# Hybrid attention and RWKV layer with convolutional feed-forward, in three token blocks

A Trainium2 kernel in Tile, and a series of changes to it. Each change is traced through the code, then its result is given.

The kernel runs three blocks of 704 tokens, each cut into halves of 384 and 320 columns. `unit` loads a weight by DMA and splits it into a rounded F32R part and a remainder in one of two `wp` slots, and `mm3` multiplies the parts in three matmuls per step into a `psd` bank. While those matmuls are issued, `tick` advances generators for attention, the chunk preparation and the recurrence; `chain` solves 64-token chunks one after another in `psc` banks and carries the state in `self.S`. ScalarE and VectorE empty the PSUM banks, and DMAs pass intermediate results through DRAM tiles. Semaphores follow from the recorded reads and writes of each tile, and a slot is handed on when every access to the earlier tile is done.

## The inputs

The reference program's inputs, by name, type and shape:

~~~text
x_prompt: float32 [1, 2048, 1024]
x_sample: float32 [8, 8, 1024]
cache_win_k: float32 [1, 8, 128, 2, 64]
cache_win_v: float32 [1, 8, 128, 2, 64]
state_shift: float32 [1, 8, 1792]
state_wkv: float32 [1, 8, 8, 64, 64]
state_ffn_conv: float32 [1, 8, 2, 2816]
norm_attn: float32 [1, 1024]
w_in: float32 [1, 1024, 4608]
b_gate: float32 [1, 2048]
attn_sinks: float32 [1, 8]
mu_shift: float32 [1, 1792]
w0: float32 [1, 512]
w_lora_up: float32 [1, 64, 512]
a0: float32 [1, 512]
a_lora_up: float32 [1, 64, 512]
g_lora_up: float32 [1, 128, 512]
k_k: float32 [1, 512]
k_a: float32 [1, 512]
r_k: float32 [1, 8, 64]
lnx_w: float32 [1, 512]
lnx_b: float32 [1, 512]
w_branch_attn: float32 [1, 512, 1024]
w_branch_rwkv: float32 [1, 512, 1024]
w_out: float32 [1, 1024, 1024]
norm_ffn: float32 [1, 1024]
w_ffn_in: float32 [1, 1024, 5632]
ffn_conv_w: float32 [1, 3, 2816]
ffn_conv_b: float32 [1, 2816]
w_ffn_out: float32 [1, 2816, 1024]
norm_final: float32 [1024]
~~~

## The kernel

This version passes the check below. Parts that the changes do not touch are left out, as marked.

~~~python
import math
from collections import deque
from contextlib import ExitStack
import numpy as np
import concourse.bass as bass
import concourse.tile as tile
from concourse import mybir
F32 = mybir.dt.float32
F32R = mybir.dt.float32r
I32 = mybir.dt.int32
ACT = mybir.ActivationFunctionType
ALU = mybir.AluOpType
AX = mybir.AxisListType
P = 128
TP, TS = 2048, 64
TT = TP + TS
T = 704
NB = 3
HALF = ((0, 384), (384, 320))
KT = 8
FF = 22
GRP = ((0, 4), (4, 4), (8, 4), (12, 4), (16, 4), (20, 2))
C = 64
TICKS = (0, 3, 6)
LAG = tuple((j, h) for j in range(6) for h in range(2)) + ((6, 0), (7, 0), (6, 1), (7, 1))
LAM = math.exp(-0.5)
EPS = 1e-6
LNX = 64e-5
NEG = -1e30
PAR = {}
# ... lines 31 to 36 left out
NPAR = _n
CST = {}
# ... lines 39 to 43 left out
NCST = _n
def constants():
    c = np.zeros((P, NCST), np.float32)
    def put(name, a):
        o, w = CST[name]
        c[:, o:o + w] = a
# ... lines 50 to 74 left out
def sample_masks():
    i = np.arange(P)
    out = np.full((P, 2, 192), NEG, np.float32)
    k = np.arange(64)
    tok = i % 8
    for e in range(2):
        b = 4 * e + i // 32
        out[:, e, :128] = np.where(np.arange(128)[None, :] >= tok[:, None], 0.0, NEG)
        ok = (k[None, :] // 8 == b[:, None]) & (k[None, :] % 8 <= tok[:, None])
        out[:, e, 128:] = np.where(ok, 0.0, NEG)
    return out
class Kernel:
    def __init__(self, tc, i, o, es):
        self.tc, self.nc, self.i, self.o, self.es = tc, tc.nc, i, o, es
        pool = lambda name, bufs, **k: es.enter_context(self.pool(name, bufs, **k))
        self.cp = pool("cst", 1)
        self.dp = pool("dram", 1, space=bass.MemoryType.DRAM)
        self.sp = pool("small", 2)
        self.tp = pool("tmp", 3)
        self.wr = pool("wraw", 2)
        self.wp = pool("wsplit", 2)
        self.kp_ = pool("keep", 2)
        self.pb = {k: pool("ps" + k, n, space=bass.MemoryType.PSUM) for k, n in (("d", 3), ("r", 3), ("c", 2))}
        self.nw, self.ahead = 0, {}
        self.streams = {}
    def pool(self, name, bufs=1, **k):
        if "space" not in k:
            k["reuse_waits"] = "tile"
        return self.tc.tile_pool(name=name, bufs=bufs, **k)
    def bank(self, k="r"):
        return self.pb[k].tile([P, 512], F32, tag="ps" + k, name="ps" + k)
    def dbank(self):
        return self.bank("d")
    def tmp(self, name="t"):
        return self.tp.tile([P, 384], F32, tag="t", name=name)
    def ntmp(self, name):
        return self.tp.tile([P, 384], F32, tag="n", name=name, bufs=2)
    def small(self, w, tag):
        return self.sp.tile([P, w], F32, tag=tag, name=tag)
    def par(self, name, k=0, n=1):
        o = PAR[name][0]
        return self.pt[:, o + k:o + k + n]
    def cst(self, name):
        o, w = CST[name]
        return self.ct[:, o:o + w]
    def load_cst(self, pool, name):
        o, w = CST[name]
        t = pool.tile([P, w], F32, name=name)
        self.nc.sync.dma_start(t, self.i["cst"][:, o:o + w])
        return t
    def setup(self):
        nc, cp, dp = self.nc, self.cp, self.dp
        self.cr = {}
        for name in ("cj", "blk"):
            self.cr[name] = cp.tile([P, CST[name][1]], F32R, name=f"{name}r")
            nc.gpsimd.tensor_copy(self.cr[name], self.cst(name))
        der = cp.tile([P, 64], F32, name="der")
        used = [0]
        def derived(name, src, w, s, a):
            t = der[:, used[0]:used[0] + w]
            used[0] += w
            nc.vector.tensor_scalar(t, self.par(src, 0, w), s, a, op0=ALU.mult, op1=ALU.add)
            return t
# ... lines 138 to 145 left out
        self.halo = cp.tile([P, 14], F32, name="halo")
        nc.vector.memset(self.halo, 0.0)
        self.chalo = cp.tile([P, FF, 2], F32, name="chalo")
        nc.vector.memset(self.chalo, 0.0)
        self.S = [cp.tile([P, 4, 64], F32, name=f"S{k}") for k in range(2)]
        nc.vector.memset(self.S[0], 0.0)
        self.sx = 0
        d = lambda name, shape: dp.tile(shape, F32, name=name)
# ... lines 154 to 168 left out
    def push(self, stream, *gens):
        self.streams.setdefault(stream, deque()).extend([g, 0] for g in gens)
    def tick(self):
        for q in self.streams.values():
            if q:
                if q[0][1] > 0:
                    q[0][1] -= 1
                    continue
                try:
                    q[0][1] = next(q[0][0]) or 0
                except StopIteration:
                    q.popleft()
    def drain(self, *names):
        while any(self.streams.get(n) for n in names):
            for n in names:
                q = self.streams.get(n)
                if q:
                    try:
                        next(q[0][0])
                    except StopIteration:
                        q.popleft()
    def unit(self, src, w=None):
        nc = self.nc
        if w is None:
            w = self.wp.tile([P, 2, 1024], F32R, tag="wp", name="wp")
        raw = self.wr.tile([P, 1024], F32, tag="wr", name="wr")
        self.load = nc.sync.dma_start(raw, src).ins
        nc.scalar.copy(w[:, 0], raw)
        eng = nc.gpsimd if self.nw % 3 else nc.vector
        self.nw += 1
        eng.tensor_tensor(w[:, 1], raw, w[:, 0].bitcast(F32), op=ALU.subtract)
        return w
    def split(self, hi, lo, src, eng=None):
        self.nc.scalar.copy(hi, src)
        (eng or self.nc.vector).tensor_tensor(lo, src, hi.bitcast(F32), op=ALU.subtract)
    def mm3(self, ps, w, act, c0, n, k0=0, nk=8, wk0=None, start=True, stop=True):
        nc = self.nc
        for k in range(nk):
            if (k0 + k) % 8 in TICKS:
                self.tick()
            wk = (k0 + k) if wk0 is None else wk0 + k
            for j, (a, b) in enumerate(((0, 0), (0, 1), (1, 0))):
                nc.tensor.matmul(ps[:, :n], w[:, a, wk * 128:(wk + 1) * 128], act[:, k0 + k, b, c0:c0 + n],
                                 start=(start and k == 0 and j == 0), stop=(stop and k == nk - 1 and j == 2))
    def parts(self, pool, src, n, bufs=1):
        t = pool.tile([P, 2, 384], F32R, tag="parts", name="parts", bufs=bufs)
        self.split(t[:, 0, :n], t[:, 1, :n], src, self.nc.gpsimd)
        return t
    def spread(self, name, pool, src, n, pk):
        t = self.parts(pool, src, n)
        ps = self.bank(pk)
        for u in range(2):
            self.nc.tensor.matmul(ps[:, :n], self.cr[name], t[:, u, :n], start=(u == 0), stop=(u == 1))
        return ps
    def rsqrt(self, m, n, k):
        nc = self.nc
        y = self.small(n, "nwy" + k)
        t = self.small(n, "nwt" + k)
        nc.vector.tensor_scalar(y.bitcast(I32), m.bitcast(I32), 1, None, op0=ALU.logical_shift_right)
        nc.vector.tensor_scalar(y.bitcast(I32), y.bitcast(I32), -1, 0x5F3759DF, op0=ALU.mult, op1=ALU.add)
        for _ in range(3):
            nc.vector.scalar_tensor_tensor(t, y, -0.5, y, op0=ALU.mult, op1=ALU.mult)
            nc.vector.tensor_tensor(t, t, m, op=ALU.mult)
            nc.vector.scalar_tensor_tensor(y, t, 1.5, y, op0=ALU.add, op1=ALU.mult)
        return y
    def squares(self, acc, x, k, n):
        nc = self.nc
        for u in range(2):
            self.square(acc[:, :n], x[:, u], k + u, n, nc.vector)
    def square(self, acc, x, k, n, eng):
        if k == 0:
            self.nc.scalar.activation(acc, x, ACT.Square)
            return
        sq = self.ntmp("sq")
        self.nc.scalar.activation(sq[:, :n], x, ACT.Square)
        eng.tensor_tensor(acc, acc, sq[:, :n], op=ALU.add)
    def scaled(self, h, k, c0, n, x, par):
        hi, lo = h[:, k, 0, c0:c0 + n], h[:, k, 1, c0:c0 + n]
        self.nc.scalar.activation(hi, x, ACT.Identity, scale=self.par(par, k))
        self.nc.vector.scalar_tensor_tensor(lo, x, self.par(par, k), hi.bitcast(F32), op0=ALU.mult, op1=ALU.subtract)
    def sums(self, x, n):
        acc = self.tp.tile([P, 384], F32, tag="acc", name="acc", bufs=2)
        for k in range(0, KT, 2):
            self.squares(acc, x[:, k:k + 2], k, n)
        return acc
    def rowsums(self, acc, n, pk):
        nc = self.nc
        if n < 384:
            nc.gpsimd.memset(acc[:, n:], 1.0)
        ps = self.bank(pk)
        for t in range(3):
            nc.tensor.matmul(ps[:, t:t + 1], acc[:, t * 128:(t + 1) * 128], self.cst("ones"), start=True, stop=True)
        return ps
    def rms(self, ps, pk):
        nc = self.nc
        m = self.small(3, "rmsm")
        nc.vector.tensor_scalar(m, ps[:, :3], 1.0 / 1024, EPS, op0=ALU.mult, op1=ALU.add)
        r = self.rsqrt(m, 3, "d")
        return r[:].unsqueeze(2).to_broadcast([P, 3, 128])
    def normed(self, h, k, c0, n, x, pb):
        nc = self.nc
        t = self.ntmp("h")
        nc.vector.scalar_tensor_tensor(t[:, :n], x, self.par("norm_attn", k), pb[:, :n], op0=ALU.mult, op1=ALU.mult)
        self.split(h[:, k, 0, c0:c0 + n], h[:, k, 1, c0:c0 + n], t[:, :n], nc.gpsimd if k % 2 else nc.vector)
    @staticmethod
    def bigtile(pool, tag):
        return pool.tile([P, KT, 2, T], F32R, tag=tag, name=tag)
    def proj(self, b, j):
        if j in self.ahead:
            return self.ahead.pop(j)()
        w = self.unit(self.i["w_in"][j])
        out = []
        for hf, (c0, n) in enumerate(HALF):
            ps = self.dbank()
            self.mm3(ps, w, self.h, c0, n)
            out.append(ps if b else self.timed(ps, hf))
        return out
    def start(self, hp, xp):
        nc = self.nc
        self.pt = self.cp.tile([P, NPAR], F32, name="pt")
        self.ct = self.cp.tile([P, CST["m65"][0]], F32, name="ct")
        xs = [xp.tile([P, KT, 384], F32, tag="x", name="x") for _ in HALF]
        def load(hf, k, step):
            c0, n = HALF[hf]
            nc.sync.dma_start(xs[hf][:, k:k + step, :n], self.i["xT"][:, k:k + step, c0:c0 + n])
        js = (18, 19)
        load(0, 0, 2)
        nc.sync.dma_start(self.pt, self.i["par"])
        w = [self.unit(self.i["w_in"][js[0]])]
        for k in range(2, KT, 2):
            load(0, k, 2)
        nc.sync.dma_start(self.ct, self.i["cst"][:, :CST["m65"][0]])
        w.append(self.unit(self.i["w_in"][js[1]]))
        load(1, 0, 4)
        load(1, 4, 4)
        self.h = self.bigtile(hp, "h")
        self.rb0 = hp.tile([P, T], F32, name="rb0")
        accs = []
        for x, (c0, n), eng in zip(xs, HALF, (nc.vector, nc.gpsimd)):
            acc = self.tp.tile([P, 384], F32, tag="acc", name="acc", bufs=2)
            accs.append(acc)
            for k in range(KT):
                self.scaled(self.h, k, c0, n, x[:, k, :n], "norm_attn")
                self.square(acc[:, :n], x[:, k, :n], k, n, eng)
        self.setup()
        ps = [[self.dbank() for _ in js], [self.dbank()]]
        rms = lambda hf: self.rms(self.rowsums(accs[hf], HALF[hf][1], "c"), "c")
        def spread(r, hf):
            c0, n = HALF[hf]
            nc.scalar.copy(self.rb0[:, c0:c0 + n], self.turned(r, "c")[:, :n])
        for u in range(2):
            self.mm3(ps[0][u], w[u], self.h, *HALF[0])
# ... lines 321 to 331 left out
    def timed(self, ps, hf):
        c0, n = HALF[hf]
        t = self.tmp("p0")
        self.nc.vector.tensor_tensor(t[:, :n], ps[:, :n], self.rb0[:, c0:c0 + n], op=ALU.mult)
        return t
    def load_h(self, b, hp):
        h = self.bigtile(hp, "h")
        self.push("n", self.load_steps(b, h))
        return h
    def load_steps(self, b, h):
        nc = self.nc
        for c0, n in HALF:
            def pair(k):
                t = self.tp.tile([P, 2, 384], F32, tag="xv", name="xv", bufs=2)[:, :, :n]
                with self.tc.issue_after(self.load):
                    nc.sync.dma_start(t, self.i["xT"][:, k:k + 2, b * T + c0:b * T + c0 + n])
                return t
            acc = self.tp.tile([P, 384], F32, tag="acc", name="acc", bufs=2)
# ... lines 350 to 356 left out
            for k in range(0, KT, 2):
# ... lines 358 to 360 left out
                yield
    def proj_attn(self, b, js):
        nc = self.nc
        last = b + 1 == NB
# ... lines 365 to 398 left out
    def softmax(self, ap, s, nq, nk, sink, nsink, mx):
        nc = self.nc
        nm = ap.tile([P, 4], F32, tag="nm", name="nm")
        nc.vector.scalar_tensor_tensor(nm[:nq], mx[:nq], -0.125, nsink[:nq], op0=ALU.mult, op1=ALU.min)
        rs = ap.tile([P, 4], F32, tag="rs", name="rs")
        es = ap.tile([P, 4], F32, tag="es", name="es")
# ... lines 405 to 413 left out
    def scores(self, ap, s, h, ps, mask, nq, nk, mx):
        self.nc.vector.tensor_tensor_reduce(out=s[:nq, h, :nk], in0=ps, in1=mask, scale=1.0, scalar=NEG,
                                            op0=ALU.add, op1=ALU.max, accum_out=mx[:nq, h:h + 1])
    def attn_prompt(self, b, ap):
# ... lines 418 to 420 left out
        def front(t0):
# ... lines 422 to 425 left out
            q = ap.tile([P, 4, 2, 128], F32, tag="q", name="q")
            k = ap.tile([P, 2, 256], F32, tag="k", name="k")
# ... lines 428 to 433 left out
            v = ap.tile([P, 2, 128], F32, tag="v", name="v", bufs=2)
# ... lines 435 to 437 left out
            q2 = ap.tile([P, 2, 4, 2, 128], F32R, tag="q2", name="q2")
            k2 = ap.tile([P, 2, 256], F32R, tag="k2", name="k2")
# ... lines 440 to 444 left out
        def head(f, g):
            nq, nk, _, mask, q2, k2, _ = f
            s = ap.tile([P, 4, 256], F32, tag="s", name="s", bufs=2)
            mx = ap.tile([P, 4], F32, tag="mx", name="mx")
# ... lines 449 to 463 left out
        for n, (t0, g) in enumerate(items):
# ... lines 465 to 473 left out
            for kh, w, _ in parts:
# ... lines 475 to 478 left out
                pT = ap.tile([P, 4, 128], F32, tag="pT", name="pT", bufs=2)
# ... lines 480 to 492 left out
            ot = ap.tile([P, 2, 128], F32, tag="ot", name="ot")
# ... lines 494 to 496 left out
    def attn_sample(self, ap):
        nc, b = self.nc, NB - 1
        c0 = T - TS
        kc = ap.tile([P, 8, 128], F32, tag="s", name="kc", bufs=2)
        nc.sync.dma_start(kc, self.i["kcT"])
        vc = ap.tile([P, 8, 128], F32, tag="s", name="vc", bufs=2)
        nc.sync.dma_start(vc, self.i["vc"])
        kn = ap.tile([P, 64], F32, tag="ot", name="kn")
        nc.sync.dma_start(kn, self.kd[b][:, 128 + c0:])
        vn = ap.tile([64, P], F32, tag="v", name="vn", bufs=2)
        nc.sync.dma_start(vn, self.vd[b][128 + c0:])
        q4 = ap.tile([P, 4, 64], F32, tag="k", name="q4")
# ... lines 509 to 512 left out
        qs = ap.tile([P, 8, 4, 8], F32, tag="o", name="qs")
        nc.vector.tensor_copy(qs, q4[:].rearrange("p h (b i) -> p b h i", i=8))
        sm = ap.tile([P, 2, 192], F32, tag="pT", name="sm", bufs=2)
        nc.sync.dma_start(sm, self.i["attm"])
        s = ap.tile([P, 4, 192], F32, tag="q2", name="ss")
        mx = ap.tile([P, 4], F32, tag="mx", name="mxs")
# ... lines 519 to 528 left out
        sk = ap.tile([P, 2, 2], F32, tag="sk", name="sk")
        nsk = ap.tile([P, 2, 2], F32, tag="nsk", name="nsk")
# ... lines 531 to 534 left out
        pc = ap.tile([P, 4, 128], F32, tag="pT", name="pc", bufs=2)
        pn = ap.tile([P, 4, 128], F32, tag="pT", name="pn", bufs=2)
# ... lines 537 to 553 left out
        ot = ap.tile([P, 4, 64], F32, tag="o", name="ots")
# ... lines 555 to 560 left out
    def proj_rwkv(self, b, j, pp):
# ... lines 562 to 565 left out
        x = pp.tile([P, T], F32, tag="xs", name="xs", bufs=4)
        mu, mu1 = self.par("mu", j), self.mu1[:, j:j + 1]
        def mix(dst, prev):
            nc.vector.scalar_tensor_tensor(dst, prev, mu, dst, op0=ALU.mult, op1=ALU.add)
# ... lines 570 to 586 left out
    def segs(self, b, hf):
        if b == NB - 1 and hf == 1:
            return ((0, 0, 4, 64), (256, 260, 8, 8)), 332, self.m65s
        n = HALF[hf][1] // 64
        return ((0, 0, n, 64),), 65 * n, self.m65
    @staticmethod
    def pl(t, sg):
        o, _, r, w = sg
        return t[:, o:o + r * w].rearrange("p (r w) -> p r w", w=w)
    @staticmethod
    def v65(t, sg, s):
        _, o, r, w = sg
        return t[:, o:o + r * (w + 1)].rearrange("p (r w) -> p r w", w=w + 1)[:, :, s:s + w]
    @staticmethod
    def chv(t, sg, rows, k):
        o, _, r, w = sg
        if w == 64:
            return t[rows, 0:r, k * 64:(k + 1) * 64]
        return t[rows, 4, k * 64:(k + 1) * 64].rearrange("p (b i) -> p b i", i=8)
    def lora(self, ps, u, p, c0, n):
        o = u * 512 + p * 128
        for v in range(2):
            self.nc.tensor.matmul(ps[:, :n], self.wau[:, v, o:o + 128], self.lor[u][:, c0:c0 + n], start=(v == 0), stop=(v == 1))
    def prep(self, b, p, hf, xk, xv, xr, pp, st):
# ... lines 611 to 615 left out
        t384 = lambda name: pp.tile([P, 384], F32, tag=name, name=name)
        t390 = lambda name: pp.tile([P, 390], F32, tag=name, name=name)
# ... lines 618 to 643 left out
        kb = pp.tile([P, 6, 128], F32, tag="kb", name="kb")
# ... lines 645 to 659 left out
        ar = pp.tile([P, 6, 128], F32, tag="ar", name="ar")
# ... lines 661 to 679 left out
        vt = pp.tile([P, 3, 2, 64], F32, tag="vt", name="vt")
        vf = vt[:].rearrange("p a r v -> p (a r v)")
        full = n // 128
        nc.scalar.copy(vf[:, :full * 128], ps[:, :full * 128])
        if full < 3:
            nc.scalar.copy(vf[:64, 256:], ps[:64, 256:384])
        for u in range(2):
            k = (nch + 1 - u) // 2
            for r_ in range(2):
                nc.sync.dma_start(self.vvd[b][hf][u:nch:2, :, r_, p].rearrange("c t v -> t c v"),
                                  vt[u * 64:(u + 1) * 64, :k, r_])
        for u in range(0, nch, 4):
            yield
            k = min(4, nch - u)
            ps = self.bank()
            for c in range(k):
                nc.tensor.transpose(ps[:, c * 128:(c + 1) * 128], kb[:, u + c], self.cst("ident"))
            kt = pp.tile([P, 4, 128], F32, tag="m", name="kt", bufs=2)
            nc.scalar.copy(kt[:, :k].rearrange("p c j -> p (c j)"), ps[:, :k * 128])
            nc.sync.dma_start(self.kbd[b][hf][u:u + k, :, p].rearrange("c q j -> q c j"), kt[:, :k])
        for u in range(0, nch, 4):
            k = min(4, nch - u)
            for r_ in range(2):
                yield
                rows = slice(r_ * 64, r_ * 64 + 64)
                ps = self.bank()
                for c in range(k):
                    nc.tensor.matmul(ps[:, c * 128:(c + 1) * 128], kb[rows, u + c], ar[rows, u + c], start=True, stop=True)
                m = pp.tile([P, 4, 128], F32, tag="m", name="m", bufs=2)
                kpr = k
                if len(sgs) > 1 and u + k == nch:
                    kpr = k - 1
                    nc.vector.tensor_tensor(m[:, kpr], ps[:, kpr * 128:k * 128], self.masks, op=ALU.mult)
                if kpr:
                    nc.vector.tensor_tensor(m[:, :kpr], ps[:, :kpr * 128].rearrange("p (c j) -> p c j", j=128),
                                            self.cst("maskp").unsqueeze(1).to_broadcast([P, kpr, 128]), op=ALU.mult)
                nc.sync.dma_start(self.md[b][hf][u:u + k, :, p, r_].rearrange("c q j -> q c j"), m[:, :k])
                o = 64 - r_ * 64
                sl = slice(p * nch + u, p * nch + u + k)
                nc.gpsimd.tensor_copy(st["nd"][o:o + 32, sl], m[o:o + 32, :k, 0:32])
                nc.gpsimd.tensor_copy(st["nd"][o + 32:o + 64, sl], m[o + 32:o + 64, :k, 32:64])
                nc.gpsimd.tensor_copy(st["n12"][o:o + 32, sl], m[o:o + 32, :k, 32:64])
    def headsum(self, sq, sel, least, eps, k):
        nc = self.nc
        ps = self.bank(k)
        for t in range(3):
            nc.tensor.matmul(ps[:, 2 * t:2 * t + 2], sq[:, t * 128:(t + 1) * 128], self.cst(sel), start=True, stop=True)
        m = self.small(6, "hsm" + k)
        if eps is None:
            nc.vector.tensor_scalar(m, ps[:, :6], least, None, op0=ALU.max)
        else:
            nc.vector.tensor_scalar(m, ps[:, :6], eps, None, op0=ALU.add)
        r = self.rsqrt(m, 6, k)
        rb = self.sp.tile([P, 3, 128], F32, tag="rb" + k, name="rb", bufs=1)
# ... lines 734 to 736 left out
    def turned(self, rb, k):
        pb = self.bank(k)
        for t in range(3):
            self.nc.tensor.transpose(pb[:, t * 128:(t + 1) * 128], rb[:, t], self.cst("ident"))
        return pb
    def inverse(self, b, hf, ip, st):
# ... lines 743 to 746 left out
        nb = ip.tile([P, 32, 32], F32, tag="nb", name="nb")
        nc.vector.transpose(nb, nd[:].rearrange("p b t -> p t b"))
        qb = ip.tile([P, 32, 32], F32, tag="qb", name="qb")
        nc.gpsimd.memset(qb, 0.0)
        nc.gpsimd.memset(qb[:].rearrange("p t s -> p (t s)")[:, ::33], 1.0)
        for s in range(31):
            k = 31 - s
            t = ip.tile([P, 256], F32, tag="qt", name="qt")
# ... lines 755 to 758 left out
        q = ip.tile([P, 32, 64], F32, tag="qi", name="qinv")
        t1 = ip.tile([P, 32, 32], F32, tag="nb", name="t1")
# ... lines 761 to 767 left out
        g = ip.tile([P, 24, 32], F32, tag="g", name="g")
        yield 18
        for u in range(0, ns, 16):
# ... lines 771 to 783 left out
            for c in range(k):
                for r in range(2):
                    o = 64 - r * 64
                    nc.tensor.matmul(ps[o:o + 32, c * 32:(c + 1) * 32], g[o + 32:o + 64, u + c],
                                     q[o + 32:o + 64, u + c, 32:64], start=True, stop=True)
            for r in range(2):
                rows = slice(64 - r * 64, 96 - r * 64)
                nc.scalar.copy(q[rows, u:u + k, 32:64], ps[rows, :k * 32].rearrange("p (c j) -> p c j", j=32))
        for p in range(4):
            nc.sync.dma_start(self.qqd[b][hf][:nch, :, p].rearrange("c q j -> q c j"), q[:, p * nch:(p + 1) * nch])
    def load_chunk(self, b, hf, c, kp):
        nc = self.nc
        ar = kp.tile([P, 4, 128], F32, tag="car", name="car")
        nc.sync.dma_start(ar, self.ard[b][hf][c])
        m = kp.tile([P, 4, 2, 128], F32, tag="cm", name="cm")
        nc.sync.dma_start(m, self.md[b][hf][c])
        kb = kp.tile([P, 4, 128], F32, tag="ckb", name="ckb")
        nc.sync.dma_start(kb, self.kbd[b][hf][c])
        vu = kp.tile([P, 4, 2, 64], F32, tag="cvu", name="cvu")
        nc.sync.dma_start(vu[0:64, :, 0], self.vvd[b][hf][c][:, 0])
        nc.sync.dma_start(vu[64:128, :, 1], self.vvd[b][hf][c][:, 1])
        q = kp.tile([P, 4, 64], F32, tag="cq", name="cq")
        nc.sync.dma_start(q, self.qqd[b][hf][c])
        return ar, m, kb, vu, q
    HR = tuple((p, r, slice(r * 64, r * 64 + 64), slice(64 - r * 64, 128 - r * 64)) for p in range(4) for r in range(2))
    def solve(self, x_first, m, vu, q, kp):
        nc = self.nc
        ps = self.bank("c")
        for p, r, hr, orow in self.HR:
            out = ps[orow, p * 64:(p + 1) * 64]
            x_first(out, p, r, hr)
            nc.tensor.matmul(out, m[hr, p, r, 0:64], vu[hr, p, r], start=False, stop=True)
        x = kp.tile([P, 256], F32, tag="cx", name="cx")
        nc.vector.tensor_copy(x, ps[:, :256])
        yield 1
        ps = self.bank("c")
        for p, r, hr, orow in self.HR:
            nc.tensor.matmul(ps[orow, p * 64:(p + 1) * 64], q[orow, p], x[orow, p * 64:(p + 1) * 64], start=True, stop=True)
        pv = ps[:, :256].rearrange("p (a v) -> p a v", v=64)
        nc.scalar.copy(vu[64:128, :, 0], pv[64:128])
        nc.vector.tensor_copy(vu[0:64, :, 1], pv[0:64])
        yield 1
    def chain(self, b, hf, kp, y, st):
        nc = self.nc
        for c in range(HALF[hf][1] // 64):
            ar, m, kb, vu, q = self.load_chunk(b, hf, c, kp)
            if c == 0:
                yield 6
            if b == NB - 1 and hf == 1 and c == 4:
                yield from self.chain_sample(ar, m, kb, vu, q, kp, y, st)
                continue
            S, S2 = self.S[self.sx], self.S[1 - self.sx]
            self.sx = 1 - self.sx
            yield from self.solve(lambda out, p, r, hr: nc.tensor.matmul(out, ar[hr, p, 0:64], S[hr, p], start=True, stop=False),
                       m, vu, q, kp)
            ps = self.bank("c")
            for p, r, hr, orow in self.HR:
                nc.tensor.matmul(ps[hr, p * 64:(p + 1) * 64], kb[:, p, hr], vu[:, p, r], start=True, stop=True)
            pv = ps[:, :256].rearrange("p (a v) -> p a v", v=64)
            nc.vector.tensor_tensor(S2, pv, S, op=ALU.add)
            nc.vector.tensor_tensor(S2, S2, st["pc"][:, :, c:c + 1].to_broadcast([P, 4, 64]), op=ALU.mult)
            ps = self.bank("c")
            for p, r, hr, orow in self.HR:
                out = ps[hr, p * 64:(p + 1) * 64]
                nc.tensor.matmul(out, S[hr, p], ar[hr, p, 64:128], start=True, stop=False)
                nc.tensor.matmul(out, vu[:, p, r], m[:, p, r, 64:128], start=False, stop=True)
            nc.scalar.copy(y[:, :, c * 64:(c + 1) * 64], ps[:, :256].rearrange("p (a v) -> p a v", v=64))
            yield 1
    def chain_sample(self, ar, m, kb, vu, q, kp, y, st):
        nc = self.nc
        s0 = kp.tile([P, 8, 4, 64], F32, tag="s0", name="s0", bufs=1)
        nc.sync.dma_start(s0, self.i["s0T"])
        def spread(p, k):
            t = kp.tile([P, 8, 64], F32, tag="arm", name="arm")
            nc.gpsimd.memset(t, 0.0)
            dst = bass.AP(tensor=t.tensor, offset=t[:].offset, ap=[t[:].ap[0], [72, 8], [1, 8]])
            nc.vector.tensor_copy(dst, ar[:, p, k * 64:(k + 1) * 64].rearrange("p (b i) -> p b i", i=8))
            return t
        arm = {}
        def first(out, p, r, hr):
            if r == 0:
                arm[p] = spread(p, 0)
            for e in range(8):
                nc.tensor.matmul(out, arm[p][hr, e], s0[hr, e, p], start=(e == 0), stop=False)
        yield from self.solve(first, m, vu, q, kp)
        ps = self.bank("c")
        for p, r, hr, orow in self.HR:
            if r == 0:
                t = spread(p, 1)
            out = ps[hr, p * 64:(p + 1) * 64]
            for e in range(8):
                nc.tensor.matmul(out, s0[hr, e, p], t[hr, e], start=(e == 0), stop=False)
            nc.tensor.matmul(out, vu[:, p, r], m[:, p, r, 64:128], start=False, stop=True)
        nc.scalar.copy(y[:, :, 256:320], ps[:, :256].rearrange("p (a v) -> p a v", v=64))
        for e in range(8):
            yield
            vm = kp.tile([P, 4, 2, 64], F32, tag="vm", name="vm")
            nc.vector.tensor_scalar(vm, vu, self.cst("bm")[:, e:e + 1], None, op0=ALU.mult)
            ps = self.bank("c")
            for p, r, hr, orow in self.HR:
                nc.tensor.matmul(ps[hr, p * 64:(p + 1) * 64], kb[:, p, hr], vm[:, p, r], start=True, stop=True)
            nc.vector.tensor_tensor(s0[:, e], ps[:, :256].rearrange("p (a v) -> p a v", v=64), s0[:, e], op=ALU.add)
            nc.vector.tensor_tensor(s0[:, e], s0[:, e], st["pcs"][:, :, e:e + 1].to_broadcast([P, 4, 64]), op=ALU.mult)
        nc.sync.dma_start(self.o["wkvs"], s0)
    def groupnorm(self, b, hf, p, y, kp, gup, gs):
        nc = self.nc
        c0, n = HALF[hf]
        t384 = lambda name: kp.tile([P, 384], F32, tag=name, name=name, bufs=1)
        ps = self.spread("cj", kp, y[:, p, :n], n, "c")
        d = t384("gd")
        nc.scalar.copy(d[:, :n], ps[:, :n])
        sq = t384("gsq")
        nc.scalar.activation(sq[:, :n], ps[:, :n], ACT.Square)
        if n < 384:
            nc.gpsimd.memset(sq[:, n:], 1.0)
        yield 5
        rb = self.headsum(sq, "selm", None, LNX, "c")
        yield 5
        r = self.turned(rb, "c")
# ... lines 903 to 906 left out
        nc.gpsimd.tensor_tensor(d[:, :n], d[:, :n], bv[:, :n], op=ALU.add)
        ps = self.bank("c")
        nc.tensor.matmul(ps[:, :n], gup[:, p * 128:(p + 1) * 128], gs[:, :n], start=True, stop=True)
        nc.vector.tensor_tensor(d[:, :n], d[:, :n], ps[:, :n], op=ALU.mult)
        nc.sync.dma_start(self.rd[b][p][:, c0:c0 + n], d[:, :n])
        yield
    def gates(self, b, js):
        nc = self.nc
        for j in js:
            for (c0, n), ps in zip(HALF, self.proj(b, 20 + j)):
                t = self.tmp("g") if b else ps
                nc.scalar.activation(t[:, :n], ps[:, :n], ACT.Tanh, bias=self.bgh[:, j:j + 1], scale=0.5)
                nc.sync.dma_start(self.gd[b][j][:, c0:c0 + n], t[:, :n])
    def merge(self, b, xp, op, msp, mg):
        nc = self.nc
        os_ = self.bigtile(op, "o")
        for k in range(8):
            t = mg.tile([P, T], F32, tag="ol", name="ol", bufs=5)
            with self.tc.high_priority(offset=2000):
                load = nc.sync.dma_start(t, self.od[b][:, k] if k < 4 else self.rd[b][k - 4])
            with self.tc.high_priority(offset=300):
                self.split(os_[:, k, 0], os_[:, k, 1], t)
        ms = self.bigtile(msp, "h")
        for j in range(8):
            w = self.unit(self.i["w_br"][j])
            gt = mg.tile([P, 2, T], F32, tag="gt", name="gt", bufs=2)
            for br in range(2):
                with self.tc.high_priority(offset=300):
                    nc.sync.dma_start(gt[:, br], self.gd[b][8 * br + j])
            for c0, n in HALF:
                m = []
                for br in range(2):
# ... lines 939 to 941 left out
                    nc.vector.scalar_tensor_tensor(t[:, :n], gt[:, br, c0:c0 + n], 1.0, ps[:, :n],
                                                   op0=ALU.add, op1=ALU.mult)
                    m.append(t)
                nc.gpsimd.tensor_tensor(m[0][:, :n], m[0][:, :n], m[1][:, :n], op=ALU.add)
                hi, lo = ms[:, j, 0, c0:c0 + n], ms[:, j, 1, c0:c0 + n]
                nc.scalar.activation(hi, m[0][:, :n], ACT.Copy, scale=0.5)
                nc.vector.scalar_tensor_tensor(lo, m[0][:, :n], 0.5, hi.bitcast(F32), op0=ALU.mult, op1=ALU.subtract)
        x = xp.tile([P, KT, T], F32, tag="x1", name="x1")
        with self.tc.issue_after(load.ins):
            for k in range(0, KT, 4):
                nc.sync.dma_start(x[:, k:k + 4], self.i["xT"][:, k:k + 4, b * T:(b + 1) * T])
        ws = {}
        for j, hf in LAG:
            if j not in ws:
                ws[j] = self.unit(self.i["w_out"][j])
            c0, n = HALF[hf]
            ps = self.dbank()
            self.mm3(ps, ws[j], ms, c0, n)
            xv = x[:, j, c0:c0 + n]
            nc.vector.tensor_tensor(xv, xv, ps[:, :n], op=ALU.add)
        return x
    def ffn(self, b, x, op, mp, ahead, done):
# ... lines 964 to 967 left out
        rb = mp.tile([P, T], F32, name="rb")
        def norms():
            for c0, n in HALF:
                r = self.rms(self.rowsums(self.sums(x[:, :, c0:c0 + n], n), n, "r"), "r")
                yield 1
                pb = self.turned(r, "r")
                nc.scalar.copy(rb[:, c0:c0 + n], pb[:, :n])
        for c0, n in HALF:
            for k in range(KT):
                self.scaled(h2, k, c0, n, x[:, k, c0:c0 + n], "norm_ffn")
        self.push("n", norms())
        for f0, nf in GRP:
            if ahead and f0 == 8:
                ahead()
            ft = mp.tile([P, 4, 2, T], F32R, tag="ff", name="ff")
            for q in range(nf):
                f = f0 + q
                gb = mp.tile([P, 722], F32, tag="gb", name="gb")
                c = mp.tile([P, T], F32, tag="cc", name="cc")
                cw = [self.par("cw", 22 * u + f) for u in range(3)]
                nc.vector.tensor_copy(gb[:, 0:2], self.chalo[:, f])
                if last:
                    sv = gb[:, 642:722].rearrange("p (b i) -> p b i", i=10)
                    nc.vector.tensor_copy(sv[:, :, 0:2], self.cst_s[:, f])
                w = [None, None]
                up = mp.tile([P, T], F32, tag="up", name="up")
                for r, hf in (((0, 0), (1, 0), (0, 1), (1, 1)) if f == 0 else ((0, 0), (0, 1), (1, 0), (1, 1))):
                    if w[r] is None:
                        w[r] = self.unit(self.i["w_fi"][r, f])
                    c0, n = HALF[hf]
                    ps = self.dbank()
                    self.mm3(ps, w[r], h2, c0, n)
# ... lines 1000 to 1004 left out
                    if np_ < n:
                        parts.append((sv[:, :, 2:], lambda t, o: t[:, o + np_:o + n].rearrange("p (b i) -> p b i", i=8)))
                    for dst, view in parts:
                        nc.vector.tensor_tensor(dst, view(ps, 0), view(rb, c0), op=ALU.mult)
# ... lines 1009 to 1020 left out
                for hf, (c0, n) in enumerate(HALF):
                    cv = c[:, c0:c0 + n]
                    nc.vector.tensor_tensor(cv, cv, up[:, c0:c0 + n], op=ALU.mult)
                    self.split(ft[:, q, 0, c0:c0 + n], ft[:, q, 1, c0:c0 + n], cv)
            per = 8 // nf
            order = [(j, h) for j in range(8) for h in range(2)]
            if per == 4:
                order.sort(key=lambda u: u[1])
            ws = {}
            for j, hf in order:
                if j // per not in ws:
                    ws[j // per] = self.unit(self.i["w_fo"][f0 + j // per])
                c0, n = HALF[hf]
                ps = self.dbank()
                self.mm3(ps, ws[j // per], ft, c0, n, nk=nf, wk0=(j % per) * nf)
                xv = x[:, j, c0:c0 + n]
                nc.vector.tensor_tensor(xv, xv, ps[:, :n], op=ALU.add)
                if f0 + nf == FF:
                    done(hf, j)
    def final(self, b, x):
        nc = self.nc
        accs = []
        def done(hf, j):
            c0, n = HALF[hf]
            if j == 0:
                accs.append(self.tp.tile([P, 384], F32, tag="acc", name="acc", bufs=2))
            self.square(accs[hf][:, :n], x[:, j, c0:c0 + n], j, n, nc.gpsimd)
            if j == KT - 1:
                nc.scalar.dma_start(self.xd[b][:, :, c0:c0 + n], x[:, :, c0:c0 + n])
                if hf:
                    self.push("n", self.final_steps(b, accs))
        return done
    def final_steps(self, b, accs):
        nc = self.nc
        yield 12
        for (c0, n), acc in zip(HALF, accs):
# ... lines 1057 to 1059 left out
            for k in range(0, KT, 2):
                xv = self.tp.tile([P, 2, 384], F32, tag="xv", name="xv", bufs=2)[:, :, :n]
# ... lines 1062 to 1067 left out
    def final_last(self, b, x, fp):
        nc = self.nc
        accs = [self.tp.tile([P, 384], F32, tag="acc", name="acc", bufs=2) for _ in HALF]
        def norm(hf):
# ... lines 1072 to 1075 left out
            rb = fp.tile([P, 384], F32, tag=("cc", "up")[hf], name="rbl")
# ... lines 1077 to 1087 left out
        def done(hf, j):
            c0, n = HALF[hf]
            acc, xv = accs[hf][:, :n], x[:, j, c0:c0 + n]
            self.square(acc, xv, j, n, nc.gpsimd if j < 6 else nc.vector)
            if j == KT - 1:
                self.push("mn"[1 - hf], norm(hf))
        return done
    def rwkv_prep(self, b, ep, lp, sts, between):
        nc = self.nc
        for hf, st in enumerate(sts):
            st["nd"] = lp.tile([P, 32, 32], F32, name=f"nd{hf}")
            nc.gpsimd.memset(st["nd"], 0.0)
            st["n12"] = lp.tile([P, 24, 32], F32, name=f"n12{hf}")
        x = self.proj_rwkv(b, 12, ep)
        nc.scalar.activation(x[0:64], x[0:64], ACT.Tanh)
        self.lor = [ep.tile([P, T], F32R, name=f"lor{u}") for u in range(2)]
        for u in range(2):
            rows, other = slice(u * 64, u * 64 + 64), slice(64 - u * 64, 128 - u * 64)
            nc.scalar.copy(self.lor[u][rows], x[rows])
            nc.vector.tensor_tensor(self.lor[u][other], x[rows], self.lor[u][rows].bitcast(F32), op=ALU.subtract)
        x = self.proj_rwkv(b, 13, ep)
        nc.scalar.activation(x, x, ACT.Tanh, scale=0.5)
# ... lines 1110 to 1117 left out
    def inputs(self, b, ahead=None):
# ... lines 1119 to 1121 left out
        sts = [{"pc": kp.tile([P, 4, 6], F32, tag=f"pc{hf}", name=f"pc{hf}")} for hf in range(2)]
        if last:
            sts[1]["pcs"] = kp.tile([P, 4, 8], F32, tag="pcs", name="pcs", bufs=1)
        self.sts[b] = sts
        with self.pool("late") as lp:
            with self.pool("early") as ep:
                self.m65 = self.load_cst(ep, "m65")
                self.wau = ep.tile([P, 2, 1024], F32R, name="wau")
                self.unit(self.i["wau"], self.wau)
                if last:
                    self.shp = ep.tile([P, 14], F32, name="shp")
                    self.shs = ep.tile([P, 14, 8], F32, name="shs")
                    self.sst = ep.tile([P, 14, 8], F32, name="sst")
                    nc.sync.dma_start(self.sst, self.i["sst"])
                    self.masks, self.m65s = self.load_cst(ep, "masks"), self.load_cst(ep, "m65s")
                def between(p):
                    self.proj_attn(b, ((0, 1), (2, 4), (5,), (3,))[p])
                    if p > 1:
                        self.gates(b, ((0,), (1, 2))[p - 2])
# ... lines 1141 to 1145 left out
            with self.pool("att") as ap:
                self.push("r", *(self.inverse(b, hf, ap, sts[hf]) for hf in range(2)))
                self.push("a", self.attn_prompt(b, ap))
                if last:
                    self.push("a", self.attn_sample(ap))
                    with self.tc.issue_after(self.load):
                        for new, old in (("wks", "kcT"), ("wvs", "vcT")):
                            nc.sync.dma_start(self.o[new][:, :, :120], self.i[old][:, :, 8:])
# ... lines 1154 to 1158 left out
    def recur(self, b, kp):
        sts = self.sts[b]
        gup = kp.tile([P, 512], F32, name="gup", bufs=1)
        self.nc.sync.dma_start(gup, self.i["gup"])
        for hf in range(2):
            c0, n = HALF[hf]
            gs = kp.tile([P, 384], F32, tag="gs", name="gs", bufs=1)
            self.nc.sync.dma_start(gs[:, :n], self.gsd[b][:, c0:c0 + n])
            y = kp.tile([P, 4, 384], F32, tag="y", name="y", bufs=1)
# ... lines 1168 to 1172 left out
    def ffn_stage(self, b, x, op, ahead=None):
        nc = self.nc
        with self.pool("ffp") as fp:
            if b == NB - 1:
                self.cvp = fp.tile([P, FF, 2], F32, name="cvp")
                self.cvs = fp.tile([P, FF, 8, 2], F32, name="cvs")
                self.cst_s = fp.tile([P, FF, 8, 2], F32, name="cst_s")
# ... lines 1180 to 1192 left out
                def ahead():
                    right.append(es.enter_context(self.pool("h", side="right")))
                    return self.load_h(1, right[0])
# ... lines 1196 to 1204 left out
                def ahead():
                    self.h = self.load_h(2, hp)
# ... lines 1207 to 1222 left out
OUTS = {
# ... lines 1224 to 1226 left out
def lay_out(d):
# ... lines 1228 to 1231 left out
    def tiles(w):
        n = w.shape[1] // P
        return w.reshape(-1, P, n, P).transpose(2, 1, 0, 3).reshape(n, P, -1)
# ... lines 1235 to 1246 left out
    i["wau"] = np.tile(np.concatenate([d["w_lora_up"][0], d["a_lora_up"][0]], 1), (2, 1))
# ... lines 1248 to 1281 left out
def kernel(**inputs):
    import concourse.bacc as bacc
    from concourse.bass_utils import run_bass_kernel_spmd
    arrays = lay_out(inputs)
    nc = bacc.Bacc("TRN2", target_bir_lowering=False, num_devices=1)
    i = {k: nc.dram_tensor(f"in_{k}", v.shape, mybir.dt.from_np(v.dtype), kind="ExternalInput").ap() for k, v in arrays.items()}
    o = {k: nc.dram_tensor(f"out_{k}", s, F32, kind="ExternalOutput").ap() for k, s in OUTS.items()}
    with tile.TileContext(nc) as tc, ExitStack() as es:
        Kernel(tc, i, o, es).run()
    r = run_bass_kernel_spmd(nc, [{f"in_{k}": v for k, v in arrays.items()}], core_ids=[0])
    return give_back({k: r.results[0][f"out_{k}"] for k in OUTS})
~~~

## The check

Each version is built for the chip and then run in the instruction-level simulator with its race detector on. The run must end, and the outputs must be finite and agree with the reference within bounds. A version can fail by a data race (a PSUM bank conflict among them), a semaphore race, a deadlock, NaN or inf, wrong values, a read of memory that it has not written, or a refusal by the build. The simulator fills memory that was never written with NaN and refuses most reads of bytes that still belong to an earlier tile. Tile gives a tile its slot at its first write; tiles of one tag take their slots in the order in which the code first writes them, while other ready work may be reordered; a deadlock over slots is found when the kernel is built.

## Change 1, to the kernel above

~~~diff
--- before.py
+++ after.py
@@ -870,10 +870,12 @@
         for p, r, hr, orow in self.HR:
             if r == 0:
                 t = spread(p, 1)
-            out = ps[hr, p * 64:(p + 1) * 64]
             for e in range(8):
-                nc.tensor.matmul(out, s0[hr, e, p], t[hr, e], start=(e == 0), stop=False)
-            nc.tensor.matmul(out, vu[:, p, r], m[:, p, r, 64:128], start=False, stop=True)
+                nc.tensor.matmul(ps[hr, p * 64:(p + 1) * 64], s0[hr, e, p], t[hr, e],
+                                 start=(p == 0 and e == 0), stop=False, skip_group_check=True)
+        for p, r, hr, orow in self.HR:
+            nc.tensor.matmul(ps[hr, p * 64:(p + 1) * 64], vu[:, p, r], m[:, p, r, 64:128],
+                             start=False, stop=(p == 3), skip_group_check=True)
         nc.scalar.copy(y[:, :, 256:320], ps[:, :256].rearrange("p (a v) -> p a v", v=64))
         for e in range(8):
             yield
~~~

In `chain_sample`, the output matmuls are split into one pass over `s0` and `t` and a later pass over `vu` and `m`, with one `start` per row half. Two things are to be checked: whether every column block of `ps` begins from an overwrite and then accumulates, given `start=(p == 0 and e == 0)`, and whether each `t` from `spread(p, 1)` keeps its slot until its matmuls have read it.

`HR` walks `p` from 0 to 3 with `r` inside, so the first matmul on rows 0:64 is p = 0, r = 0, e = 0, and the first on rows 64:128 is p = 0, r = 1, e = 0. Only these two of the 64 in the first pass carry `start`. The Trainium skill, page "PSUM — Partial Sum Buffer", states that such a matmul clears the written bits of its whole bank over the quadrants it writes, and that one without it overwrites where the bit is clear and adds where it is set. Each half is two whole quadrants. So the blocks of p = 1, 2 and 3 overwrite at e = 0 and add for e = 1 to 7. No later `start` clears them, and the second pass adds a ninth product before `nc.scalar.copy` reads.

`t` is assigned at `r == 0`, and 16 matmuls read it before the next `spread(p, 1)`. The second pass reads only `vu` and `m`. A `memset` that needs an `arm` slot waits only for accesses earlier in the code, so even one slot would serve.

Verdict: it passes the check.

Result: the version passed the check.

## Change 2, to the kernel above

~~~diff
--- before.py
+++ after.py
@@ -96,6 +96,7 @@
         self.kp_ = pool("keep", 2)
         self.pb = {k: pool("ps" + k, n, space=bass.MemoryType.PSUM) for k, n in (("d", 3), ("r", 3), ("c", 2))}
         self.nw, self.ahead = 0, {}
+        self.made, self.left = {}, None
         self.streams = {}
     def pool(self, name, bufs=1, **k):
         if "space" not in k:
@@ -187,17 +188,31 @@
                         next(q[0][0])
                     except StopIteration:
                         q.popleft()
-    def unit(self, src, w=None):
+    def unit(self, key, w=None):
         nc = self.nc
         if w is None:
             w = self.wp.tile([P, 2, 1024], F32R, tag="wp", name="wp")
+        if key in self.made:
+            self.leave()
+            self.load = nc.sync.dma_start(w[:].bitcast(F32), self.made[key]).ins
+            return w
+        src = self.i[key[0]]
+        for k in key[1:]:
+            src = src[k]
         raw = self.wr.tile([P, 1024], F32, tag="wr", name="wr")
         self.load = nc.sync.dma_start(raw, src).ins
+        self.leave()
         nc.scalar.copy(w[:, 0], raw)
         eng = nc.gpsimd if self.nw % 3 else nc.vector
         self.nw += 1
         eng.tensor_tensor(w[:, 1], raw, w[:, 0].bitcast(F32), op=ALU.subtract)
+        self.made[key] = self.dp.tile([P, 2, 1024], F32, name="wd" + "_".join(map(str, key)))
+        self.left = (self.made[key], w[:].bitcast(F32))
         return w
+    def leave(self):
+        if self.left:
+            self.nc.sync.dma_start(*self.left)
+            self.left = None
     def split(self, hi, lo, src, eng=None):
         self.nc.scalar.copy(hi, src)
         (eng or self.nc.vector).tensor_tensor(lo, src, hi.bitcast(F32), op=ALU.subtract)
@@ -276,7 +291,7 @@
     def proj(self, b, j):
         if j in self.ahead:
             return self.ahead.pop(j)()
-        w = self.unit(self.i["w_in"][j])
+        w = self.unit(("w_in", j))
         out = []
         for hf, (c0, n) in enumerate(HALF):
             ps = self.dbank()
@@ -294,11 +309,11 @@
         js = (18, 19)
         load(0, 0, 2)
         nc.sync.dma_start(self.pt, self.i["par"])
-        w = [self.unit(self.i["w_in"][js[0]])]
+        w = [self.unit(("w_in", js[0]))]
         for k in range(2, KT, 2):
             load(0, k, 2)
         nc.sync.dma_start(self.ct, self.i["cst"][:, :CST["m65"][0]])
-        w.append(self.unit(self.i["w_in"][js[1]]))
+        w.append(self.unit(("w_in", js[1])))
         load(1, 0, 4)
         load(1, 4, 4)
         self.h = self.bigtile(hp, "h")
@@ -928,7 +943,7 @@
                 self.split(os_[:, k, 0], os_[:, k, 1], t)
         ms = self.bigtile(msp, "h")
         for j in range(8):
-            w = self.unit(self.i["w_br"][j])
+            w = self.unit(("w_br", j))
             gt = mg.tile([P, 2, T], F32, tag="gt", name="gt", bufs=2)
             for br in range(2):
                 with self.tc.high_priority(offset=300):
@@ -953,7 +968,7 @@
         ws = {}
         for j, hf in LAG:
             if j not in ws:
-                ws[j] = self.unit(self.i["w_out"][j])
+                ws[j] = self.unit(("w_out", j))
             c0, n = HALF[hf]
             ps = self.dbank()
             self.mm3(ps, ws[j], ms, c0, n)
@@ -993,7 +1008,7 @@
                 up = mp.tile([P, T], F32, tag="up", name="up")
                 for r, hf in (((0, 0), (1, 0), (0, 1), (1, 1)) if f == 0 else ((0, 0), (0, 1), (1, 0), (1, 1))):
                     if w[r] is None:
-                        w[r] = self.unit(self.i["w_fi"][r, f])
+                        w[r] = self.unit(("w_fi", r, f))
                     c0, n = HALF[hf]
                     ps = self.dbank()
                     self.mm3(ps, w[r], h2, c0, n)
@@ -1029,7 +1044,7 @@
             ws = {}
             for j, hf in order:
                 if j // per not in ws:
-                    ws[j // per] = self.unit(self.i["w_fo"][f0 + j // per])
+                    ws[j // per] = self.unit(("w_fo", f0 + j // per))
                 c0, n = HALF[hf]
                 ps = self.dbank()
                 self.mm3(ps, ws[j // per], ft, c0, n, nk=nf, wk0=(j % per) * nf)
@@ -1127,7 +1142,7 @@
             with self.pool("early") as ep:
                 self.m65 = self.load_cst(ep, "m65")
                 self.wau = ep.tile([P, 2, 1024], F32R, name="wau")
-                self.unit(self.i["wau"], self.wau)
+                self.unit(("wau",), self.wau)
                 if last:
                     self.shp = ep.tile([P, 14], F32, name="shp")
                     self.shs = ep.tile([P, 14, 8], F32, name="shs")
~~~

The change makes `unit` store each split weight in a DRAM tile at first use and load it from there on later uses. Two things are to be checked: whether the store deferred in `self.left` is issued while its `w` still holds its data and before `self.made[key]` is read, and whether a load into `w[:].bitcast(F32)` gives the matmuls the same operand as the split.

`self.made[key]` and `self.left` are set together at the end of a splitting call. The next call runs `leave` before the first write to its own `w`: ahead of the load in one branch, ahead of `nc.scalar.copy(w[:, 0], raw)` in the other. `wp` has two slots. Split n is stored in call n+1, which takes the other slot, or none where `w` is passed in; when a later call needs the slot of n, the release it waits for already counts that store. A key found in `self.made` was split in an earlier call, so its store stands earlier in the code, and the load of the same DRAM tile waits for it.

The store takes both planes of the split, 128 × 2 × 1024 words, as `w[:].bitcast(F32)`, and the load puts them back through the same view. The Trainium skill, page "DMA: Bandwidth & Descriptors", states that a float32r destination always casts and that only GpSimd's queue casts. With F32 at both ends this is a plain copy that `nc.sync` may issue, and the matmuls read the same rounded bits.

Verdict: it passes the check.

Result: the version passed the check.

## Change 3, on top of change 1

~~~diff
--- before.py
+++ after.py
@@ -699,12 +699,15 @@
             nc.sync.dma_start(self.kbd[b][hf][u:u + k, :, p].rearrange("c q j -> q c j"), kt[:, :k])
         for u in range(0, nch, 4):
             k = min(4, nch - u)
+            yield
+            pss = [self.bank() for _ in range(2)]
+            for c in range(k):
+                for r_ in range(2):
+                    rows = slice(r_ * 64, r_ * 64 + 64)
+                    nc.tensor.matmul(pss[r_][:, c * 128:(c + 1) * 128], kb[rows, u + c], ar[rows, u + c],
+                                     start=True, stop=True)
             for r_ in range(2):
-                yield
-                rows = slice(r_ * 64, r_ * 64 + 64)
-                ps = self.bank()
-                for c in range(k):
-                    nc.tensor.matmul(ps[:, c * 128:(c + 1) * 128], kb[rows, u + c], ar[rows, u + c], start=True, stop=True)
+                ps = pss[r_]
                 m = pp.tile([P, 4, 128], F32, tag="m", name="m", bufs=2)
                 kpr = k
                 if len(sgs) > 1 and u + k == nch:
@@ -806,9 +809,8 @@
         nc.sync.dma_start(q, self.qqd[b][hf][c])
         return ar, m, kb, vu, q
     HR = tuple((p, r, slice(r * 64, r * 64 + 64), slice(64 - r * 64, 128 - r * 64)) for p in range(4) for r in range(2))
-    def solve(self, x_first, m, vu, q, kp):
-        nc = self.nc
-        ps = self.bank("c")
+    def solve(self, x_first, m, vu, q, kp, ps, beside=None):
+        nc = self.nc
         for p, r, hr, orow in self.HR:
             out = ps[orow, p * 64:(p + 1) * 64]
             x_first(out, p, r, hr)
@@ -834,20 +836,22 @@
                 continue
             S, S2 = self.S[self.sx], self.S[1 - self.sx]
             self.sx = 1 - self.sx
+            ps, py = self.bank("c"), self.bank("c")
+            def from_state():
+                for p, r, hr, orow in self.HR:
+                    nc.tensor.matmul(py[hr, p * 64:(p + 1) * 64], S[hr, p], ar[hr, p, 64:128],
+                                     start=(p == 0), stop=False, skip_group_check=True)
             yield from self.solve(lambda out, p, r, hr: nc.tensor.matmul(out, ar[hr, p, 0:64], S[hr, p], start=True, stop=False),
-                       m, vu, q, kp)
-            ps = self.bank("c")
+                       m, vu, q, kp, ps, from_state)
             for p, r, hr, orow in self.HR:
                 nc.tensor.matmul(ps[hr, p * 64:(p + 1) * 64], kb[:, p, hr], vu[:, p, r], start=True, stop=True)
+            for p, r, hr, orow in self.HR:
+                nc.tensor.matmul(py[hr, p * 64:(p + 1) * 64], vu[:, p, r], m[:, p, r, 64:128],
+                                 start=False, stop=(p == 3), skip_group_check=True)
             pv = ps[:, :256].rearrange("p (a v) -> p a v", v=64)
             nc.vector.tensor_tensor(S2, pv, S, op=ALU.add)
             nc.vector.tensor_tensor(S2, S2, st["pc"][:, :, c:c + 1].to_broadcast([P, 4, 64]), op=ALU.mult)
-            ps = self.bank("c")
-            for p, r, hr, orow in self.HR:
-                out = ps[hr, p * 64:(p + 1) * 64]
-                nc.tensor.matmul(out, S[hr, p], ar[hr, p, 64:128], start=True, stop=False)
-                nc.tensor.matmul(out, vu[:, p, r], m[:, p, r, 64:128], start=False, stop=True)
-            nc.scalar.copy(y[:, :, c * 64:(c + 1) * 64], ps[:, :256].rearrange("p (a v) -> p a v", v=64))
+            nc.scalar.copy(y[:, :, c * 64:(c + 1) * 64], py[:, :256].rearrange("p (a v) -> p a v", v=64))
             yield 1
     def chain_sample(self, ar, m, kb, vu, q, kp, y, st):
         nc = self.nc
@@ -865,7 +869,7 @@
                 arm[p] = spread(p, 0)
             for e in range(8):
                 nc.tensor.matmul(out, arm[p][hr, e], s0[hr, e, p], start=(e == 0), stop=False)
-        yield from self.solve(first, m, vu, q, kp)
+        yield from self.solve(first, m, vu, q, kp, self.bank("c"))
         ps = self.bank("c")
         for p, r, hr, orow in self.HR:
             if r == 0:
~~~

The change interleaves the two row halves of the mask matmuls in `prep`, gives `solve` a bank and a `beside` argument, and accumulates `chain`'s output in `py`. Two things are to be checked: whether `from_state` writes `py` before the matmuls with `start=False` add to it, and whether `ps`, `py` and the bank that `solve` takes fit the two slots of `psc`.

`solve` now takes `beside=None`, but its body, from `x_first(out, p, r, hr)` to the copies into `vu`, has no call of `beside`. `from_state` never runs. The only writes to `py` are the eight matmuls of `vu` with `m`, all with `start=False`.

`solve` still takes its own `ps = self.bank("c")` for `q` and `x`. `chain`'s `ps` holds one `psc` slot until `nc.vector.tensor_tensor(S2, pv, S, op=ALU.add)`; `solve`'s bank holds the other until `vu` is copied. `py` gets a slot at its first write and takes that one, so three tiles fit two slots.

The `q` matmuls each had `start=True`. By the Trainium skill, page "PSUM — Partial Sum Buffer", each cleared its quadrants' bits in the bank and set those of its own columns, so columns 192:256 stay set in both halves. The p = 3 matmul into `py` therefore adds, reading words that belong to `solve`'s bank. That read is refused. The missing product of `S` and `ar` is a second fault, seen only when outputs are compared.

Verdict: it reads memory that it has not written, or goes out of bounds.

Result: the version read memory that it had not written, or went out of bounds.

~~~text
RuntimeError: Attempt to read data for psum tensor psc_5304 (id: 249) accessed memory that's potentially conflicting with
  - psc_5339 (line 105, 
~~~

## Change 4, to the kernel above

~~~diff
--- before.py
+++ after.py
@@ -699,12 +699,15 @@
             nc.sync.dma_start(self.kbd[b][hf][u:u + k, :, p].rearrange("c q j -> q c j"), kt[:, :k])
         for u in range(0, nch, 4):
             k = min(4, nch - u)
+            yield
+            pss = [self.bank() for _ in range(2)]
+            for c in range(k):
+                for r_ in range(2):
+                    rows = slice(r_ * 64, r_ * 64 + 64)
+                    nc.tensor.matmul(pss[r_][:, c * 128:(c + 1) * 128], kb[rows, u + c], ar[rows, u + c],
+                                     start=True, stop=True)
             for r_ in range(2):
-                yield
-                rows = slice(r_ * 64, r_ * 64 + 64)
-                ps = self.bank()
-                for c in range(k):
-                    nc.tensor.matmul(ps[:, c * 128:(c + 1) * 128], kb[rows, u + c], ar[rows, u + c], start=True, stop=True)
+                ps = pss[r_]
                 m = pp.tile([P, 4, 128], F32, tag="m", name="m", bufs=2)
                 kpr = k
                 if len(sgs) > 1 and u + k == nch:
~~~

In `prep`, the change takes two banks at once and alternates the matmuls of the two row halves between them, with one `yield` per group of chunks. Two things are to be checked: whether the three slots of `psr` suffice while both banks of `pss` are held, and whether each `m` is formed from the bank that holds its own half's finished products.

After the one `yield` of a group, the step runs through the matmuls and both passes of `for r_ in range(2):` without another. No other stream's first write falls between those of the two banks in `pss`, so they are consecutive tiles of `psr` and take two of its three slots. Each is last read by `nc.vector.tensor_tensor` into `m`, which needs the products, a mask and one of two `m` slots. Those slots, which `kt` shares, return after the stores to `self.kbd` or `self.md` and the copies into `st`, none of which waits for a `psr` slot, so no circle forms.

Rows 0:64 of `kb` and `ar` go to `pss[0]`, rows 64:128 to `pss[1]`. `k` is at most 4, and 4 × 128 fp32 columns fill one 2 KiB bank. Each product is a single matmul with `start=True, stop=True`; a later `start` clears bits, not data, so finished columns stay. The alternating row halves never write one bank. `ps = pss[r_]` picks the bank of its own half, and its reads wait for all k matmuls into it.

Verdict: it passes the check.

Result: the version passed the check.

## Change 5, on top of change 4

~~~diff
--- before.py
+++ after.py
@@ -809,20 +809,21 @@
         nc.sync.dma_start(q, self.qqd[b][hf][c])
         return ar, m, kb, vu, q
     HR = tuple((p, r, slice(r * 64, r * 64 + 64), slice(64 - r * 64, 128 - r * 64)) for p in range(4) for r in range(2))
-    def solve(self, x_first, m, vu, q, kp):
-        nc = self.nc
-        ps = self.bank("c")
+    def solve(self, x_first, m, vu, q, kp, ps, beside=None):
+        nc = self.nc
         for p, r, hr, orow in self.HR:
             out = ps[orow, p * 64:(p + 1) * 64]
             x_first(out, p, r, hr)
             nc.tensor.matmul(out, m[hr, p, r, 0:64], vu[hr, p, r], start=False, stop=True)
         x = kp.tile([P, 256], F32, tag="cx", name="cx")
         nc.vector.tensor_copy(x, ps[:, :256])
+        if beside:
+            beside()
         yield 1
-        ps = self.bank("c")
         for p, r, hr, orow in self.HR:
-            nc.tensor.matmul(ps[orow, p * 64:(p + 1) * 64], q[orow, p], x[orow, p * 64:(p + 1) * 64], start=True, stop=True)
-        pv = ps[:, :256].rearrange("p (a v) -> p a v", v=64)
+            nc.tensor.matmul(ps[orow, 256 + p * 64:320 + p * 64], q[orow, p], x[orow, p * 64:(p + 1) * 64],
+                             start=True, stop=True)
+        pv = ps[:, 256:].rearrange("p (a v) -> p a v", v=64)
         nc.scalar.copy(vu[64:128, :, 0], pv[64:128])
         nc.vector.tensor_copy(vu[0:64, :, 1], pv[0:64])
         yield 1
@@ -837,11 +838,18 @@
                 continue
             S, S2 = self.S[self.sx], self.S[1 - self.sx]
             self.sx = 1 - self.sx
+            ps, py = self.bank("c"), self.bank("c")
+            def from_state():
+                for p, r, hr, orow in self.HR:
+                    nc.tensor.matmul(py[hr, p * 64:(p + 1) * 64], S[hr, p], ar[hr, p, 64:128],
+                                     start=(p == 0), stop=False, skip_group_check=True)
             yield from self.solve(lambda out, p, r, hr: nc.tensor.matmul(out, ar[hr, p, 0:64], S[hr, p], start=True, stop=False),
-                       m, vu, q, kp)
-            ps = self.bank("c")
+                       m, vu, q, kp, ps, from_state)
             for p, r, hr, orow in self.HR:
                 nc.tensor.matmul(ps[hr, p * 64:(p + 1) * 64], kb[:, p, hr], vu[:, p, r], start=True, stop=True)
+            for p, r, hr, orow in self.HR:
+                nc.tensor.matmul(py[hr, p * 64:(p + 1) * 64], vu[:, p, r], m[:, p, r, 64:128],
+                                 start=False, stop=(p == 3), skip_group_check=True)
             pv = ps[:, :256].rearrange("p (a v) -> p a v", v=64)
             nc.vector.tensor_tensor(S2, pv, S, op=ALU.add)
             nc.vector.tensor_tensor(S2, S2, st["pc"][:, :, c:c + 1].to_broadcast([P, 4, 64]), op=ALU.mult)
@@ -868,15 +876,17 @@
                 arm[p] = spread(p, 0)
             for e in range(8):
                 nc.tensor.matmul(out, arm[p][hr, e], s0[hr, e, p], start=(e == 0), stop=False)
-        yield from self.solve(first, m, vu, q, kp)
+        yield from self.solve(first, m, vu, q, kp, self.bank("c"))
         ps = self.bank("c")
         for p, r, hr, orow in self.HR:
             if r == 0:
                 t = spread(p, 1)
-            out = ps[hr, p * 64:(p + 1) * 64]
             for e in range(8):
-                nc.tensor.matmul(out, s0[hr, e, p], t[hr, e], start=(e == 0), stop=False)
-            nc.tensor.matmul(out, vu[:, p, r], m[:, p, r, 64:128], start=False, stop=True)
+                nc.tensor.matmul(ps[hr, p * 64:(p + 1) * 64], s0[hr, e, p], t[hr, e],
+                                 start=(p == 0 and e == 0), stop=False, skip_group_check=True)
+        for p, r, hr, orow in self.HR:
+            nc.tensor.matmul(ps[hr, p * 64:(p + 1) * 64], vu[:, p, r], m[:, p, r, 64:128],
+                             start=False, stop=(p == 3), skip_group_check=True)
         nc.scalar.copy(y[:, :, 256:320], ps[:, :256].rearrange("p (a v) -> p a v", v=64))
         for e in range(8):
             yield
~~~

The change makes `solve` use both halves of one bank, starts `chain`'s output early in `py` through `beside`, and regroups `chain_sample`'s output matmuls. Two things are to be checked: whether other users of `psc` can get a slot, in code order, while `ps` and `py` stay held across yields, and whether a single `start` per row half leaves every column block of `py` and of the sample bank correctly accumulated.

`ps` is first written in `solve`'s first loop and `py` in `beside()`, with no `yield` between, so they take `psc`'s two slots consecutively. Over `solve`'s two yields another stream may ask for a tile. Until both are released, `chain` first-writes no further `psc` tile: `q` with `x` fills columns 256:512 of `ps`, and `kb` with `vu` reuses 0:256, already copied to `x`. The releases, after `nc.vector.tensor_tensor(S2, pv, S, op=ALU.add)` and the last `py` matmul, depend on no waiting tile. The kept `ps = self.bank("c")` below is written after both in code.

`from_state` sets `start` once on rows 0:64 and once on 64:128, clearing the bits of the whole bank there, so p = 1 to 3 overwrite. The `start=True` matmuls in between hit the bank of `ps`, and `vu` with `m` then adds. No line reads `py`; `y` comes from the kept block, a closed pair of matmuls per column block. In the sample bank, p = 1 to 3 likewise overwrite at e = 0, add seven times, then add `vu`.

Verdict: it passes the check.

Result: the version passed the check.

## Change 6, on top of change 2

~~~diff
--- before.py
+++ after.py
@@ -193,7 +193,6 @@
         if w is None:
             w = self.wp.tile([P, 2, 1024], F32R, tag="wp", name="wp")
         if key in self.made:
-            self.leave()
             self.load = nc.sync.dma_start(w[:].bitcast(F32), self.made[key]).ins
             return w
         src = self.i[key[0]]
~~~

The change removes the `self.leave()` call from the branch of `unit` that loads an already stored weight, so only units that split a new weight issue the deferred store. Two things are to be checked: whether every store held in `self.left` is issued before its `self.made[key]` is loaded, and whether the `w` it reads still owns its `wp` slot when it is issued.

`leave` is now called on one line, after `self.load = nc.sync.dma_start(raw, src).ins`, in the branch that splits. A pair in `self.left` goes out only when a key not yet in `self.made` arrives. `merge` reads sixteen gates, and `gates` calls `self.proj(b, 20 + j)`, so the `w_in` keys end at 35. `ffn` drops what `ahead()` returns, so the one with `return self.load_h(1, right[0])` serves `inputs`: block 1's activations arrive during block 0's projections. That early load fits block 1's projections running before block 0's `merge` splits a `w_br` key; they then ask only for keys already made. With ("w_in", 35) pending, none of these calls runs `leave`, and the load of that key reads a DRAM tile that was never written: 128 × 2 × 1024 words of NaN.

The pending `w` keeps its `wp` slot, since a release waits for all accesses, the later store included; that does not help a load from DRAM.

The last key split of all is a second fault: no new key follows, so its store is never issued. The `w_in` key is met first, in block 1's projections.

Verdict: it produces NaN or inf.

Result: the version produced NaN or inf.

~~~text
NonfiniteError: wdw_in_35_5189 has 262144 nan elements, 100%
~~~
